# A change to a kernel

A Trainium2 kernel in Tile. Each change is traced through the code before it is run; then its result is given, and at the end why.

## The inputs

From the reference program:

~~~python
D_MODEL = 1024
BATCH = 1
SEQ = 256
DEPTH = 2
GRID_W = 64
CTX_LEN = 256
EPS = 1e-6
N_MOD = 9
MIX_W = D_MODEL
POOL_W = MIX_W // 4
GLA_W = MIX_W // 4
ATT_W = MIX_W // 4
FNET_W = MIX_W - POOL_W - GLA_W - ATT_W
POOL_WINDOWS = (2, 4, 8, 16)
POOL_GW = POOL_W // len(POOL_WINDOWS)
GLA_HEADS = 4
GLA_DV = GLA_W // GLA_HEADS
GLA_DK = GLA_DV // 2
GLA_RANK = 16
GLA_TAU = 16.0
GLA_CHUNK = 64
ATT_HD = 64
ATT_QH = ATT_W // ATT_HD
ATT_KVH = 2
ATT_GROUP = ATT_QH // ATT_KVH
ROPE_FREQS = ATT_HD // 4
ROPE_THETA = 10000.0
Q_BLOCK = 128
FNET_HEADS = 4
FNET_HD = FNET_W // FNET_HEADS
D_FF = 2816
PROJ_SIZES = (POOL_W,
              GLA_HEADS * GLA_DK, GLA_HEADS * GLA_DK, GLA_W, GLA_RANK, GLA_RANK, GLA_W,
              ATT_QH * ATT_HD, ATT_KVH * ATT_HD, ATT_KVH * ATT_HD,
              FNET_W)
D_IN = sum(PROJ_SIZES)
kernel_name = 'hybrid_parallel_group_diffusion_block'
_drawn_inputs = setup_inputs
def setup_inputs(seed: int = 0) -> dict:
    key = jax.random.key(seed)
    ks = jax.random.split(key, 24)
    f32 = jnp.float32
    L, D = DEPTH, D_MODEL
    def nrm(k, shape, s):
        return jax.random.normal(k, shape, f32) * s
    return {
        'x': nrm(ks[0], (BATCH, SEQ, D), 1.0),
        'c': nrm(ks[1], (BATCH, D), 1.0),
        'ctx': nrm(ks[2], (BATCH, CTX_LEN, D), 1.0),
        'c_ctx': nrm(ks[3], (D,), 1.0),
        'w_mod': nrm(ks[4], (L, D, N_MOD * D), 0.5 * D ** -0.5),
        'b_mod': nrm(ks[5], (L, N_MOD * D), 0.01),
        'norm_g': 1.0 + nrm(ks[6], (L, 3, D), 0.02),
        'ffn_wg': nrm(ks[7], (L, 2, D, D_FF), D ** -0.5),
        'ffn_wu': nrm(ks[8], (L, 2, D, D_FF), D ** -0.5),
        'ffn_wd': nrm(ks[9], (L, 2, D_FF, D), D_FF ** -0.5),
        'w_in': nrm(ks[10], (L, D, D_IN), D ** -0.5),
        'w_out': nrm(ks[11], (L, MIX_W, D), MIX_W ** -0.5),
        'pool_w': nrm(ks[12], (L, len(POOL_WINDOWS), POOL_GW, POOL_GW), POOL_GW ** -0.5),
        'pool_scale': 1.0 + nrm(ks[13], (L, POOL_W), 0.1),
        'gla_wa': nrm(ks[14], (L, 2, GLA_RANK, GLA_HEADS * GLA_DK), GLA_RANK ** -0.5),
        'gla_ba': nrm(ks[15], (L, 2, GLA_HEADS * GLA_DK), 0.1),
        'gla_norm': 1.0 + nrm(ks[16], (L, GLA_DV), 0.02),
        'att_qnorm': 1.0 + nrm(ks[17], (L, ATT_HD), 0.02),
        'att_knorm': 1.0 + nrm(ks[18], (L, ATT_HD), 0.02),
        'fnet_w': nrm(ks[19], (L, FNET_W, FNET_W), FNET_W ** -0.5),
        'final_norm': 1.0 + nrm(ks[20], (D,), 0.02),
    }
def setup_inputs(seed=0):
    import zlib
    import numpy as np
    out = dict(_drawn_inputs(seed))
    spreads = {}
    factors = {'b_mod': 4.073,
     'norm_g': 5.725,
     'pool_scale': 2.929,
     'gla_ba': 8.0,
     'gla_norm': 8.0,
     'att_qnorm': 8.0,
     'att_knorm': 8.0,
     'final_norm': 2.955}
    for name, (base, spread) in spreads.items():
        noise = np.random.default_rng([zlib.crc32(name.encode()), seed]).standard_normal(out[name].shape)
        drawn = base * np.exp(spread * noise) if base else spread * noise
        out[name] = __import__('jax').numpy.asarray(drawn.astype(out[name].dtype))
    for name, factor in factors.items():
        out[name] = (out[name] * factor).astype(out[name].dtype)
    return out
~~~

## The kernel

This version passes the check below. Parts that the changes do not touch are left out, as marked.

~~~python
from contextlib import ExitStack
import numpy as np
import concourse.bass as bass
import concourse.tile as tile
from concourse import mybir
from concourse._compat import with_exitstack
F32 = mybir.dt.float32
F32R = mybir.dt.float32r
U8 = mybir.dt.uint8
AF = mybir.ActivationFunctionType
ALU = mybir.AluOpType
AX = mybir.AxisListType
PSUM = bass.MemoryType.PSUM
P = 128
D = 1024
KB = D // P
NL = 256
T = 512
EPS = 1e-6
DFF = 2816
PARTS = ((0, 8), (8, 8), (16, 6))
LEVELS = (64, 32, 16, 8, 4, 2, 1)
CONST_COLS = (("trif", 128), ("trib", 128), ("strf", 128), ("strb", 128), ("hm", 256))
MIXC = sum(n for _, n in CONST_COLS)
def constants():
# ... lines 26 to 33 left out
    mix = np.concatenate([np.asarray(c[n], f64) for n, _ in CONST_COLS], axis=1).astype(np.float32)
    sel = np.zeros((P, 4, P))
    for k in range(4):
        for i in range(32):
            sel[np.arange(4) * 32 + i, k, 32 * k + i] = 1.0
    base = np.concatenate([np.eye(P), sel.reshape(P, 4 * P), np.ones((P, P))], axis=1).astype(np.float32)
    freqs = np.float32(10000.0) ** (-np.arange(16, dtype=np.float32) / np.float32(16))
    tok = np.arange(NL)
    ids = np.stack([(tok // 64).astype(np.float32), (tok % 64).astype(np.float32)], 0)
    d = np.arange(64)
# ... lines 44 to 46 left out
    rope = rope.transpose(2, 0, 1, 3).reshape(P, 256).astype(np.float32)
    n = np.arange(NL)
    an = 2 * np.pi * ((n[:, None] * n[None, :]) % NL) / NL
    sc = 1.0 / np.sqrt(256.0 * 64.0)
    dn = np.concatenate([np.cos(an[:, 0:129]) * sc, np.sin(an[:, 1:128]) * sc], axis=1)
    dn = dn.reshape(2, P, 256).transpose(1, 0, 2).reshape(P, 512)
    m = np.arange(64)
# ... lines 54 to 58 left out
    dft = np.concatenate([dn, dd.reshape(P, 256)], axis=1).astype(np.float32)
    inv = np.zeros((P, 2, NL))
    for blk in range(2):
        for hf in range(2):
            w = (2, 4, 8, 16)[2 * blk + hf]
            lo = np.clip(n - w // 2, 0, NL)
            hi = np.clip(n + w - w // 2, 0, NL)
            inv[64 * hf:64 * hf + 64, blk] = 1.0 / (hi - lo)
    inv = inv.reshape(P, 512).astype(np.float32)
    lm = np.zeros((P, len(LEVELS), P), np.float32)
    for k, s in enumerate(LEVELS):
        lm[:, k] = (p[:, None] // (2 * s) == p[None, :] // (2 * s)) & (p[:, None] // s != p[None, :] // s)
# ... lines 71 to 73 left out
def backbone_kernel(ctx: ExitStack, tc: tile.TileContext, a: dict, out: bass.AP):
    nc = tc.nc
    V, A, TE, SY = nc.vector, nc.scalar, nc.tensor, nc.sync
    cpool = ctx.enter_context(tc.tile_pool(name="cpool", bufs=1))
    wpool = ctx.enter_context(tc.tile_pool(name="wpool", bufs=3))
    npool = ctx.enter_context(tc.tile_pool(name="npool", bufs=1))
    ps = ctx.enter_context(tc.tile_pool(name="ps", bufs=4, space=PSUM))
    uid = [0]
    def nm(s):
        uid[0] += 1
        return f"{s}_{uid[0]}"
    def bank(tag="mm", lab="b"):
        bufs = {"mm": 3, "pa": 2, "sc": 1, "pt": 1, "aux": 1}[tag]
        return ps.tile([P, 512], F32, tag=tag, name=nm(lab), bufs=bufs)
    GQ = nc.gpsimd
    base = cpool.tile([P, 6 * P], F32, name="base")
    ident = base[:, 0:P]
    sel = base[:, P:5 * P].rearrange("p (c q) -> p c q", c=4)
    ones = base[:, 5 * P:6 * P]
    A.dma_start(base[:, 0:P], a["k_base"][:, 0:P])
    mhalf = cpool.tile([P, 8], F32, name="mhalf")
    V.memset(mhalf, -0.5)
    oneb = cpool.tile([P, 1], F32, name="oneb")
    V.memset(oneb, 1.0)
    xT = cpool.tile([P, KB, T], F32, name="xT")
    modT = [cpool.tile([P, 9, KB, 2], F32, name=f"modT{l}") for l in range(2)]
    gsc = [cpool.tile([P, 3, KB, 2], F32, name=f"gsc{l}") for l in range(2)]
    gate = [cpool.tile([P, 2, KB, 2], F32, name=f"gate{l}") for l in range(2)]
    scc = cpool.tile([P, KB, 2], F32, name="scc")
    vt = [cpool.tile([P, P], F32, name=f"vt{i}") for i in range(2)]
    def small_vectors(sp):
        vrow = [sp.tile([P, P], F32, name=f"vrow{l}") for l in range(2)]
        for l in range(2):
            V.memset(vrow[l][96:P, :], 0.0)
        A.dma_start(vrow[0][96:104, :], a["c"].rearrange("o (r q) -> (o r) q", q=P))
        A.dma_start(vrow[0][104:112, :], a["c_ctx"].rearrange("(r q) -> r q", q=P))
        A.dma_start(vrow[0][0:72, :], a["b_mod"][0].rearrange("(r q) -> r q", q=P))
        A.dma_start(vrow[0][72:96, :], a["norm_g"][0].rearrange("g (r q) -> (g r) q", q=P))
        GQ.dma_start(vrow[0][112:120, :], a["final_norm"].rearrange("(r q) -> r q", q=P))
        GQ.dma_start(vrow[1][0:72, :], a["b_mod"][1].rearrange("(r q) -> r q", q=P))
        GQ.dma_start(vrow[1][72:96, :], a["norm_g"][1].rearrange("g (r q) -> (g r) q", q=P))
        GQ.dma_start(vrow[1][96:100, :], a["pool_scale"].rearrange("l (r q) -> (l r) q", q=P))
        GQ.dma_start(base[:, P:], a["k_base"][:, P:])
        for l in range(2):
            pt = bank(("sc", "aux")[l], lab="pt")
            TE.transpose(pt[:, 0:P], vrow[l], ident)
            V.tensor_copy(vt[l], pt[:, 0:P])
        A.activation(scc, vt[0][:, 96:112].rearrange("p (v k) -> p k v", v=2), AF.Silu)
    def load_tokens(sp, tiles):
        n_ = 0
        ss = sp.tile([P, 4], F32, name="ss0")
        junk = sp.tile([P, D], F32, name="junk")
        for s, nmx in ((0, "x"), (1, "ctx")):
            for t in range(2):
                xr = tiles[s][:, t, :]
                SY.dma_start(xr, a[nmx][0, t * P:(t + 1) * P, :])
                A.activation(junk, xr, AF.Square, accum_out=ss[:, 2 * s + t:2 * s + t + 1])
                for hf in range(2):
                    pt = bank(("mm", "pa")[n_ % 2], lab="pt")
                    n_ += 1
                    for k in range(4):
                        TE.transpose(pt[:, k * P:(k + 1) * P], xr[:, (4 * hf + k) * P:(4 * hf + k + 1) * P], ident)
                    c0 = s * NL + t * P
                    V.tensor_copy(xT[:, 4 * hf:4 * hf + 4, c0:c0 + P],
                                  pt.rearrange("p (k q) -> p k q", k=4))
        return ss
    class First:
        def __init__(self, sp):
            self.sp = sp
            self.cp = sp.tile([P, KB, P], F32R, name="cparts")
            V.memset(self.cp.bitcast(F32), 0.0)
            cv = self.cp[:, :, 0:4].rearrange("p k (v h) -> p k v h", h=2)
            A.copy(cv[:, :, :, 0], scc)
            V.tensor_tensor(cv[:, :, :, 1], scc, cv[:, :, :, 0].bitcast(F32), ALU.subtract)
        def load(self, kb):
            raw = rawtile()
            for m in range(2):
                SY.dma_start(raw[:, :, m * P:(m + 1) * P],
                             a["w_mod"][0, :, m * D + kb * P:m * D + (kb + 1) * P].rearrange("(k p) c -> p k c", p=P))
            return raw
        def make(self, kb, raw):
            pm = bank("sc", lab="fm")
            for q in range(2):
                hi = self.sp.tile([P, 4, 256], F32R, tag="mh", name=nm("mh"), bufs=2)
                lo = self.sp.tile([P, 4, 256], F32R, tag="ml", name=nm("ml"), bufs=2)
                A.copy(hi, raw[:, 4 * q:4 * q + 4, :])
                V.tensor_tensor(lo, raw[:, 4 * q:4 * q + 4, :], hi.bitcast(F32), ALU.subtract)
                for k in range(4):
                    cp = self.cp[:, 4 * q + k, :]
                    TE.matmul(pm[:, 0:256], cp, hi[:, k, :], start=(q + k == 0), stop=False)
                    TE.matmul(pm[:, 0:256], cp, lo[:, k, :], start=False, stop=(q == 1 and k == 3))
            mrow = self.sp.tile([4, 256], F32, tag="mrow", name=nm("mrow"), bufs=2)
            A.copy(mrow, pm[0:4, 0:256])
            pt = bank("aux", lab="ft")
            for m in range(2):
                TE.transpose(pt[:, 4 * m:4 * m + 4], mrow[:, m * P:(m + 1) * P], ident[0:4, 0:4])
            msum = self.sp.tile([P, 2, 2], F32, tag="msum", name=nm("msum"), bufs=2)
            V.tensor_reduce(msum.rearrange("p m v -> p (m v)"), pt[:, 0:8].rearrange("p (q h) -> p q h", h=2),
                            axis=AX.X, op=ALU.add)
            bias = vt[0][:, 0:2 * KB].rearrange("p (m k) -> p m k", k=KB)[:, :, kb, None].broadcast_to((P, 2, 2))
            V.tensor_tensor(modT[0][:, 0:2, kb, :], msum, bias, ALU.add)
            V.tensor_scalar(gsc[0][:, 0, kb, :], modT[0][:, 1, kb, :], 1.0, vt[0][:, 72 + kb:73 + kb],
                            op0=ALU.add, op1=ALU.mult)
    ahead = []
    xtra = []
    turn = {"raw": 0, "hi": 0, "y": 0}
    nx = {"raw": 2, "hi": 2}
    def pick(tag, nb, own):
        if own is None:
            turn[tag] += 1
            own = not xtra or turn[tag] % (nb + nx[tag]) < nb
        if own or not xtra:
            return dict(pool=wpool, tag=tag, bufs=nb)
        return dict(pool=xtra[-1], tag="x" + tag, bufs=nx[tag])
    def rawtile(own=None):
        k = pick("raw", 2, own)
        return k.pop("pool").tile([P, 8, 256], F32, name=nm("raw"), **k)
    def wload(src, n, own=None):
        raw = rawtile(own)
        SY.dma_start(raw[:, 0:n, 0:src.shape[1]], src.rearrange("(k p) c -> p k c", p=P))
        return raw
    def wtiles(own=None):
        k = pick("hi", 3, own)
        pool, tag = k.pop("pool"), k.pop("tag")
        return (pool.tile([P, 8, P], F32R, tag=tag, name=nm("hi"), **k),
                pool.tile([P, 8, P], F32R, tag=tag + "l", name=nm("lo"), **k))
    def wsplit(raw, n, c0, own=None, pin=False):
        hi, lo = wtiles(own)
        i0 = A.copy(hi[:, 0:n, :], raw[:, 0:n, c0:c0 + P])
        i1 = V.tensor_tensor(lo[:, 0:n, :], raw[:, 0:n, c0:c0 + P], hi[:, 0:n, :].bitcast(F32), ALU.subtract)
        if pin:
            tc.keep_in_program_order(i0)
            tc.keep_in_program_order(i1)
        return hi, lo
    def ffn_raw(l, i, kind, f2, own=None):
        w = a["ffn_wg" if kind == "g" else "ffn_wu"][l, i]
        return wload(w[:, f2 * 256:f2 * 256 + 256], KB, own)
    def ffn_first(l, i):
        raws = {(k, 0): ffn_raw(l, i, k, 0, True) for k in ("g", "u")}
        return raws, {(k, f): wsplit(raws[k, 0], KB, f * P, True) for k, f in (("g", 0), ("u", 0), ("g", 1))}
    def mix_first(l):
        wi = a["w_in"][l]
        raw_r = wload(wi[:, 768:800], KB, True)
        raw_qk = wload(wi[:, 256:512], KB, True)
        rw = wtiles(True)[0]
        A.copy(rw[:, :, 0:32], raw_r[:, :, 0:32])
        V.tensor_tensor(rw[:, :, 32:64], raw_r[:, :, 0:32], rw[:, :, 0:32].bitcast(F32), ALU.subtract)
        return rw, [wsplit(raw_qk, KB, c, True) for c in (0, P)]
    def mm3(o, whl, ahl, kbs, n, tok0=0, first=True, last=True, k0=0):
        wh, wl = whl
        ah, al = ahl
        for q, kb in enumerate(kbs):
            st = first and q == 0
            sp_ = last and q == len(kbs) - 1
            mh = ah[:, k0 + kb, tok0:tok0 + n]
            TE.matmul(o, wh[:, kb, :], mh, start=st, stop=False)
            TE.matmul(o, wh[:, kb, :], al[:, k0 + kb, tok0:tok0 + n], start=False, stop=False)
            TE.matmul(o, wl[:, kb, :], mh, start=False, stop=sp_)
    def mod_finish(l, m0, m1, nv=2):
        for m in range(m0, m1):
            if m in (1, 4, 7):
                g = m // 3
                V.scalar_tensor_tensor(gsc[l][:, g, :, 0:nv], modT[l][:, m, :, 0:nv], 1.0,
                                       vt[l][:, 72 + 8 * g:80 + 8 * g, None].broadcast_to((P, KB, nv)),
                                       op0=ALU.add, op1=ALU.mult)
            if m in (2, 8):
                V.tensor_scalar_mul(gate[l][:, m // 6, :, 0:nv], modT[l][:, m, :, 0:nv], 0.5)
    class Mods:
        def __init__(self, pool, l, m0, m1):
            self.pool, self.l, self.m0, self.m1 = pool, l, m0, m1
            self.red = pool.tile([P, 9, 2, 32], F32, tag=f"red{m0}", name=nm("red"))
            self.steps = self._steps()
        def nvec(self, m):
            return 1 if self.l == 1 and m >= 5 else 2
        def _steps(self):
            l = self.l
            for m in range(self.m0, self.m1):
                nv = self.nvec(m)
                acc = [self.pool.tile([P, D], F32, tag=f"acc{v}", name=nm("acc")) for v in range(nv)]
                for kb in range(KB):
                    wm = self.pool.tile([P, D], F32, tag="wmb", name=nm("wmb"), bufs=2)
                    SY.dma_start(wm, a["w_mod"][l, kb * P:(kb + 1) * P, m * D:(m + 1) * D])
                    for v in range(nv):
                        if kb == 0:
                            ins = V.tensor_scalar_mul(acc[v], wm, scc[:, kb, v:v + 1])
                        else:
                            ins = V.scalar_tensor_tensor(acc[v], wm, scc[:, kb, v:v + 1], acc[v],
                                                         op0=ALU.mult, op1=ALU.add)
                        if v == 0:
# ... lines 263 to 265 left out
                for v in range(nv):
                    tr = self.pool.tile([P, D], F32, tag="tr", name=nm("tr"))
                    V.transpose(tr, acc[v])
                    V.tensor_reduce(self.red[:, m, v, :], tr.rearrange("p (b j) -> p b j", j=32),
                                    axis=AX.X, op=ALU.add)
                yield
            groups = [(self.m0, self.m1, self.nvec(self.m0))]
            for g0, g1, nv in groups:
                pt = bank(("sc", "pt", "aux")[uid[0] % 3], lab="pt")
                n = (g1 - g0) * nv * KB
                for m in range(g0, g1):
                    for c in range(4):
                        o = (m - g0) * nv * KB
                        TE.matmul(pt[:, o:o + nv * KB],
                                  sel[:, c, :],
                                  self.red[:, m, 0:nv].rearrange("p v (k c) -> p v k c", c=4)[:, :, :, c],
                                  start=(c == 0), stop=(c == 3))
                V.tensor_tensor(modT[l][:, g0:g1, :, 0:nv],
                                pt[:, 0:n].rearrange("p (m v k) -> p m k v", v=nv, k=KB),
                                vt[l][:, g0 * KB:g1 * KB].rearrange("p (m k) -> p m k", k=KB)[:, :, :, None]
                                .broadcast_to((P, g1 - g0, KB, nv)), ALU.add)
                mod_finish(l, g0, g1, nv)
            yield
        def run(self, n=1):
            for _ in range(n):
                if next(self.steps, "end") == "end":
                    return False
            return True
    def rsqrt(out, ps, tmp, scale):
        n = out.shape[-1]
        V.tensor_scalar(tmp, ps, scale, EPS, op0=ALU.mult, op1=ALU.add)
        nc.gpsimd.tensor_tensor(out, tmp, mhalf[:, 0:n], ALU.pow)
    class Stats:
        def __init__(self, S):
            self.S, self.n = S, len(S) * NL
            self.acc = npool.tile([P, T], F32, tag="ssacc", name=nm("ssacc"))
            self.sq = None
            self.pb = {}
            self.rr = {}
        def add(self, kb, s=None):
            c = slice(0, self.n) if s is None else slice(s * NL, (s + 1) * NL)
            if kb == 0:
                A.activation(self.acc[:, c], xT[:, kb, c], AF.Square)
                return
            if kb < KB - 1:
                sq = npool.tile([P, T], F32, tag="sq", name=nm("sq"))
# ... lines 312 to 314 left out
            if self.sq is None:
                self.sq = npool.tile([P, T], F32, tag="sqz", name=nm("sqz"))
            A.activation(self.sq[:, c], xT[:, kb, c], AF.Square)
        def fin(self, s, bc=True):
            pt = bank("sc", lab="ss")
            for k in range(2):
                c = slice((2 * s + k) * P, (2 * s + k + 1) * P)
                TE.matmul(pt[:, k:k + 1], self.acc[:, c], ones[:, 0:1], start=True, stop=False)
                TE.matmul(pt[:, k:k + 1], self.sq[:, c], ones[:, 0:1], start=False, stop=True)
            self.spread(s, pt[:, 0:2], bc)
        def spread(self, s, ss, bc=True, pb=None):
            ms = npool.tile([P, 2], F32, tag="ms", name=nm("ms"), bufs=2)
            rr = npool.tile([P, 2], F32, tag="rr", name=nm("rr"), bufs=2)
            rsqrt(rr, ss, ms, 1.0 / D)
            self.rr[s] = rr
            if not bc:
                return
            dg = npool.tile([P, 2, P], F32, tag="dg", name=nm("dg"))
            for k in range(2):
                V.tensor_scalar_mul(dg[:, k, :], ident, rr[:, k:k + 1])
            pb = bank(("pt", "aux")[s], lab="pb")[:, 0:NL] if pb is None else pb[:, s * NL:(s + 1) * NL]
            TE.matmul(pb, ones, dg.rearrange("p t q -> p (t q)"), start=True, stop=True)
            self.pb[s] = pb
    def adaln_kb(st, l, g, msh, xhl, s, kb):
        xh, xl = xhl
        c = slice(s * NL, (s + 1) * NL)
        tt = npool.tile([P, NL], F32, tag="tt", name=nm("tt"), bufs=3)
        V.scalar_tensor_tensor(tt, xT[:, kb, c], gsc[l][:, g, kb, s:s + 1], st.pb[s],
                               op0=ALU.mult, op1=ALU.mult)
        sh = modT[l][:, msh, kb, s:s + 1]
        A.activation(xh[:, kb, c], tt, AF.Identity, bias=sh)
        V.scalar_tensor_tensor(xl[:, kb, c], tt, sh, xh[:, kb, c].bitcast(F32), op0=ALU.add, op1=ALU.subtract)
    def xtiles():
        return tuple(npool.tile([P, KB, T], F32R, tag=x, name=nm(x)) for x in ("xh", "xl"))
    def adaln(st, l, g, msh):
        xhl = xtiles()
        for s in st.S:
            for kb in range(KB):
                adaln_kb(st, l, g, msh, xhl, s, kb)
        return xhl
    def residual(o, m, gt, s):
        c = slice(s * NL, (s + 1) * NL)
        V.scalar_tensor_tensor(xT[:, m, c], o[:, c], gt[:, m, s:s + 1], xT[:, m, c], op0=ALU.mult, op1=ALU.add)
    def down(m_raw, nk, order, yhl, gt, S, new, bg=(), nxt=None, done=lambda m: None):
        n = len(S) * NL
        for mp in range(0, KB, 2):
            last = mp == KB - 2 and new is not None
            rd = m_raw(mp, False if last else None)
            if not last:
                for j in range(2):
# ... lines 365 to 367 left out
                    for s in S:
                        residual(po, m, gt, s)
                    if new is not None:
                        new.add(m)
                        done(m)
                    for f in bg:
                        f()
                continue
            ws = [wsplit(rd, nk, j * P, False) for j in range(2)]
            if nxt:
                ahead.append(nxt())
            pos = [bank(("mm", "pa")[j], lab="po") for j in range(2)]
            for s in S:
                for j in range(2):
                    mm3(pos[j][:, s * NL:(s + 1) * NL], ws[j], yhl, order, NL, tok0=s * NL)
                    residual(pos[j], mp + j, gt, s)
                    new.add(mp + j, s)
                    done(mp + j)
                new.fin(s, bc=new.bc)
    def group_kb(outs, ahl, kb, c):
        ah, al = ahl
        for o, (wh, wl) in outs:
            TE.matmul(o[:, c], wh[:, kb, :], ah[:, kb, c], start=(kb == 0), stop=False)
            TE.matmul(o[:, c], wh[:, kb, :], al[:, kb, c], start=False, stop=False)
            TE.matmul(o[:, c], wl[:, kb, :], ah[:, kb, c], start=False, stop=(kb == KB - 1))
    def group(outs, ahl, S):
        for s in S:
            for kb in range(KB):
                group_kb(outs, ahl, kb, slice(s * NL, (s + 1) * NL))
    def half_ffn(l, i, S, st, mods_at=None, done=None, nxt=None):
        n = len(S) * NL
        new = None
        if st is not None:
            xhl = adaln(st, l, 2 * i, 6 * i)
        with tc.tile_pool(name=nm("ffn"), bufs=2) as fp:
            xtra.append(fp)
            raws, pre, early = {}, {}, {}
            boot = st is None
            if ahead:
                raws, first3 = ahead.pop()
            def chunk(kind, f, own=None):
                if (kind, f) in early:
                    return early.pop((kind, f))
                key = kind, f // 2
                if key not in raws:
                    raws[key] = ffn_raw(l, i, kind, f // 2, own)
                return wsplit(raws[key], KB, (f % 2) * P, own, pin=own is False or boot and f < 2)
            def pbank(kind):
                return bank("mm" if kind == "g" else "pa", lab="p" + kind)
            def hidden():
                return (fp.tile([P, 8, T], F32R, tag="hh", name=nm("hh"), bufs=1),
                        fp.tile([P, 8, T], F32R, tag="hl", name=nm("hl"), bufs=1))
            if st is None:
                xt = [fp.tile([P, 2, D], F32, tag=x, name=nm("xt"), bufs=1) for x in ("hh", "hl")]
                with tc.tile_pool(name="start", bufs=1) as sp:
                    small_vectors(sp)
                    ss = load_tokens(sp, xt)
                    st = Stats(S)
                    pb = bank("pt", lab="pb")
                    for s in S:
                        st.spread(s, ss[:, 2 * s:2 * s + 2], pb=pb)
                    xhl = xtiles()
                    first = First(sp)
                    raw = first.load(0)
                    first.make(0, raw)
                    for key in (("g", 0), ("u", 0), ("g", 1), ("u", 1), ("g", 2)):
                        pre[key] = (pbank(key[0]), chunk(*key))
                    for kb in range(KB):
                        for s in S:
                            adaln_kb(st, l, 0, 0, xhl, s, kb)
                        if kb + 1 < KB:
                            first.make(kb + 1, first.load(kb + 1))
                        group_kb(pre.values(), xhl, kb, slice(0, n))
            else:
                for key in (("g", 0), ("u", 0), ("g", 1)):
                    pre[key] = (pbank(key[0]), first3[key])
                group(pre.values(), xhl, S)
                for key in (("u", 1), ("g", 2)):
                    early[key] = chunk(*key, own=False)
                raws["u", 1] = ffn_raw(l, i, "u", 1, False)
                turn.update(hi=-1, raw=-1)
            mp_ = tc.tile_pool(name=nm("mods"), bufs=1)
            bga, bgb, flush = mods_at(mp_.__enter__()) if mods_at else ((), (), lambda: None)
            for f0, nf in PARTS:
                hh, hl = hidden()
                for j in range(nf):
                    pb = {}
                    for kind in ("g", "u"):
                        key = kind, f0 + j
                        if key in pre:
                            pb[kind] = pre[key][0]
                        else:
                            pb[kind] = pbank(kind)
                            mm3(pb[kind][:, 0:n], chunk(*key), xhl, range(KB), n)
                    sg = fp.tile([P, T], F32, tag="sg", name=nm("sg"))
                    hf = fp.tile([P, T], F32, tag="hf", name=nm("hf"))
                    A.activation(sg[:, 0:n], pb["g"][:, 0:n], AF.Silu)
                    V.tensor_tensor(hf[:, 0:n], pb["u"][:, 0:n], sg[:, 0:n], ALU.mult)
                    A.copy(hh[:, j, 0:n], hf[:, 0:n])
                    V.tensor_tensor(hl[:, j, 0:n], hf[:, 0:n], hh[:, j, 0:n].bitcast(F32), ALU.subtract)
                    for b in bga:
                        b()
                if f0 + nf == DFF // P:
                    new = Stats(S)
                    new.bc = done is None
                    flush()
                def rdn(mp, own):
                    return wload(a["ffn_wd"][l, i][f0 * P:(f0 + nf) * P, mp * P:(mp + 2) * P], nf, own)
                down(rdn, nf, range(nf), (hh, hl), gate[l][:, i], S, new, bgb, nxt, done or (lambda m: None))
            if mods_at:
                mp_.__exit__(None, None, None)
            xtra.pop()
        return new
    def mixer(l, st):
        co = l == 0
        NQ = T if co else NL
        S = (0, 1) if co else (0,)
        TL = (0, 1, 2, 3) if co else (0, 1)
        NT = len(TL)
# ... lines 487 to 489 left out
        def pool_(name):
            return ms.enter_context(tc.tile_pool(name=nm(name), bufs=1))
        fp, pp, ap_, gp = pool_("fnet"), pool_("pool"), pool_("att"), pool_("gp")
        mix = gp.tile([P, MIXC], F32, name=nm("mix"))
        SY.dma_start(mix, a["k_mix"])
# ... lines 495 to 498 left out
        lm = gp.tile([P, len(LEVELS) * P], U8, name=nm("lm"))
        lf = gp.tile([P, 2, T], F32, tag="E", name=nm("lf"), bufs=2)
        lfv = lf.rearrange("p a b -> p (a b)")[:, 0:len(LEVELS) * P]
        SY.dma_start(lfv, a["k_lm"])
        V.tensor_copy(lm, lfv)
        rows = gp.tile([P, 3, 64], F32, name=nm("rows"))
        for k, nme in enumerate(("gla_norm", "att_qnorm", "att_knorm")):
            SY.dma_start(rows[:, k, :], a[nme][l][None, :].broadcast_to((P, 64)))
        rT = gp.tile([65, T], F32, tag="E", name=nm("rT"), bufs=2)
        waug = gp.tile([65, 256], F32, name=nm("waug"))
# ... lines 509 to 513 left out
        SY.dma_start(waug[64:65, :], a["gla_ba"][l:l + 1].rearrange("o d c -> o (d c)"))
        def proj_fm(raw, c0, dst_cb, n=T):
            o = bank(lab="pfm")
            mm3(o[:, 0:n], wsplit(raw, KB, c0), xhl, range(KB), n)
            dst_cb(o)
        def proj_tm(raw, dst_cb, tiles):
            ws = []
            for j in range(2):
                hi, lo = wtiles()
                hi = hi.rearrange("p k c -> p (k c)").rearrange("p (k c) -> p k c", c=256)
                lo = lo.rearrange("p k c -> p (k c)").rearrange("p (k c) -> p k c", c=256)
                A.copy(hi, raw[:, 4 * j:4 * j + 4, :])
                V.tensor_tensor(lo, raw[:, 4 * j:4 * j + 4, :], hi.bitcast(F32), ALU.subtract)
                ws.append((hi, lo))
            for t in tiles:
                o = bank(lab="ptm")
                oo = o[:, 0:256]
                ts = slice(t * P, (t + 1) * P)
                for kb in range(KB):
                    wh, wl = ws[kb // 4]
                    k = kb % 4
                    TE.matmul(oo, xh[:, kb, ts], wh[:, k, :], start=(kb == 0), stop=False)
                    TE.matmul(oo, xh[:, kb, ts], wl[:, k, :], start=False, stop=False)
                    TE.matmul(oo, xl[:, kb, ts], wh[:, k, :], start=False, stop=(kb == KB - 1))
                dst_cb(t, o)
                yield
        qk = gp.tile([P, 2, T], F32, name=nm("qk"))
# ... lines 541 to 544 left out
        for s in (0, 1):
            c = slice(s * NL, (s + 1) * NL)
            for kb in range(KB):
                if kb:
                    TE.matmul(pr_[0:32, c], rw[:, kb, 0:32], xl[:, kb, c], start=False, stop=False)
                TE.matmul(pr_[0:64, c], rw[:, kb, 0:64], xh[:, kb, c], start=(kb == 0), stop=(kb == KB - 1))
                if not kb:
                    TE.matmul(pr_[0:32, c], rw[:, kb, 0:32], xl[:, kb, c], start=False, stop=False)
                group_kb(pre, xhl, kb, c)
        A.copy(rT[0:64, :], pr_[0:64, :])
        A.mul(q_[:, 0:NQ], pre[0][0][:, 0:NQ], 32.0 ** -0.5)
        A.copy(k_, pre[1][0])
        gt = []
        for t2 in range(2):
            pz = bank("pa", lab="pz")
            for k in range(2):
                t = 2 * t2 + k
                TE.matmul(pz[:, k * 256:k * 256 + 256], rT[:, t * P:(t + 1) * P], waug, start=True, stop=True)
            e = gp.tile([P, 2, 256], F32, tag="AT", name=nm("e"), bufs=4)
            ef = e.rearrange("p t c -> p (t c)")
# ... lines 565 to 569 left out
        def gtile(t, d):
            return gt[t // 2][:, t % 2, d * P:(d + 1) * P]
        bfb = gp.tile([P, 2, T], F32, name=nm("bfb"))
# ... lines 573 to 578 left out
        dec = gp.tile([P, 2, 4], F32, name=nm("dec"))
# ... lines 580 to 584 left out
        ktm = gp.tile([P, 4, P], F32, tag="og", name=nm("ktm"))
        A.copy(ktm.rearrange("p t c -> p (t c)"), pk)
        ORD = ((2, 3, 0), (3, 2, 1))
        Sst = [[None] * 3 for _ in range(2)]
        kxs = []
        for d in range(2):
# ... lines 591 to 594 left out
            kx = gp.tile([P, 3, P], F32, tag="kx", name=nm("kx"), bufs=2)
# ... lines 596 to 599 left out
        v_ = gp.tile([P, 4, 256], F32, name=nm("v"))
        def states(d):
            for k, t in enumerate(ORD[d]):
                pu = bank(lab="pus")
                TE.matmul(pu[:, 0:256], kxs[d][:, k], v_[:, t, :], start=True, stop=True)
                sn = gp.tile([P, 256], F32, tag=f"S{d}{k}", name=nm("S"))
                V.tensor_tensor(sn, pu[:, 0:256], cm["hm"], ALU.mult)
                if k:
                    V.scalar_tensor_tensor(sn, Sst[d][k - 1], dec[:, d, t:t + 1], sn, op0=ALU.mult, op1=ALU.add)
                Sst[d][k] = sn
        rope = ap_.tile([P, 2, 2, 64], F32, name=nm("rope"))
        SY.dma_start(rope.rearrange("p a t d -> p (a t d)"), a["k_rope"])
        vK = ap_.tile([P, 4, P], F32, name=nm("vK"))
        xqk = ap_.tile([P, 4, 6, 64], F32, name=nm("xqk"))
        qkT = ap_.tile([P, 3, T], F32, name=nm("qkT"))
        msq = ap_.tile([P, 4, 2, 6], F32, name=nm("msq"))
        def prep(t, o, h0, nh):
            x = xqk[:, t, h0:h0 + nh]
            ov = o[:, 0:nh * 64].rearrange("p (h d) -> p h d", d=64)
            sq = ap_.tile([P, 4, 64], F32, tag="t1", name=nm("sq"), bufs=2)[:, 0:nh]
# ... lines 620 to 630 left out
            if t < 2:
                t1 = ap_.tile([P, 4, 64], F32, tag="t1", name=nm("t1"), bufs=2)[:, 0:nh]
# ... lines 633 to 647 left out
        def kv_cb(t, o):
            prep(t, o, 4, 2)
            A.copy(vK[:, t, :], o[:, P:256])
        AT = {}
        def scores(kt, qt, merge):
            for h in range(4):
                pa = bank("pa", lab="pa")
                hp = slice(32 * h, 32 * h + 32)
                for t in TL:
                    c = slice(t * P, (t + 1) * P)
                    TE.matmul(pa[:, c], kt[hp, c], qt[hp, c], start=True, stop=True, tile_position=(32 * h, 0))
                merge(h, pa)
                yield
        def level_operands(li):
            s = LEVELS[li]
            E = gp.tile([P, 2, T], F32, tag="E", name=nm("E"), bufs=2)
            qt, kt = E[:, 0], E[:, 1]
            def vw(x):
                return x[:, 0:NQ].rearrange("p (b h s) -> p b h s", h=2, s=s)
            nb = NQ // (2 * s)
            F, B, Q, K = vw(bf), vw(bb), vw(qt), vw(kt)
# ... lines 669 to 682 left out
        def levels():
            for h in range(4):
                AT[h] = gp.tile([P, 4, P], F32, tag="AT", name=nm("AT"), bufs=4)
# ... lines 686 to 696 left out
        mg = gp.tile([P, 4, 2, 4], F32, name=nm("mg"))
        def outputs():
            qe = gp.tile([P, 2, T], F32, tag="E", name=nm("qe"), bufs=2)
# ... lines 700 to 703 left out
            for t in TL:
# ... lines 705 to 712 left out
                if t % 2:
                    sq = ap_.tile([P, 4, 64], F32, tag="t1", name=nm("sq"), bufs=2)
                else:
                    sq = gp.tile([P, 4, 64], F32, tag="kx", name=nm("sq"), bufs=2)
# ... lines 717 to 724 left out
        def unit(t, h):
# ... lines 726 to 732 left out
            mx = ap_.tile([P, 4], F32, tag="mx", name=nm("mx"), bufs=4)
            V.tensor_reduce(mx[:, 0:1], sc[:, 0:nn], axis=AX.X, op=ALU.max)
            V.tensor_scalar_mul(mx[:, 1:2], mx[:, 0:1], -0.125)
            pr = ap_.tile([P, T], F32, tag="pr", name=nm("pr"), bufs=3)
# ... lines 737 to 741 left out
            pT = ap_.tile([P, T], F32, tag="pT", name=nm("pT"), bufs=2)
# ... lines 743 to 748 left out
        def run(g):
            for _ in g:
                pass
        def drive(*streams):
            st_ = [[0, n, g] for g, n in streams]
            while st_:
                e = min(st_, key=lambda e: (e[0] + 0.5) / e[1])
                e[0] += 1
                if next(e[2], "end") == "end":
                    st_.remove(e)
# ... lines 759 to 761 left out
        def att_units():
            for t in TL:
                for h in range(4):
                    unit(t, h)
                    if yhl and later:
                        k = later.pop(0)
                        to_fm(yatt[:, k], 4, k)
                    yield
                later.append(t)
        PADW = 272
        up = pp.tile([P, 2, 2, PADW], F32, name=nm("up"))
        u_ = fp.tile([P, 4, 256], F32, name=nm("u"))
        og_ = []
        def dense():
# ... lines 776 to 779 left out
            og = gp.tile([P, 4, 256], F32, tag="og", name=nm("og"))
# ... lines 781 to 796 left out
        def ysplit_tiles():
            if not yhl:
                yhl.extend(npool.tile([P, KB, T], F32R, tag=x, name=nm("y")) for x in ("xh", "xl"))
            return yhl
        def to_fm(src, blk0, t):
            yh, yl = ysplit_tiles()
            turn["y"] += 1
            pt = bank(("aux", "sc", "pt")[turn["y"] % 3], lab="pty")
            c = slice(t * P, (t + 1) * P)
            for j in range(2):
                TE.transpose(pt[:, j * P:(j + 1) * P], src[:, j * P:(j + 1) * P], ident)
            pv = pt[:, 0:256].rearrange("p (j q) -> p j q", j=2)
            A.copy(yh[:, blk0:blk0 + 2, c], pv)
            V.tensor_tensor(yl[:, blk0:blk0 + 2, c], pv, yh[:, blk0:blk0 + 2, c].bitcast(F32), ALU.subtract)
        def ysplit(blk, src, c=slice(0, NQ)):
            yh, yl = ysplit_tiles()
            A.copy(yh[:, blk, c], src)
            V.tensor_tensor(yl[:, blk, c], src, yh[:, blk, c].bitcast(F32), ALU.subtract)
        def pool():
            inv = pp.tile([P, 2, NL], F32, name=nm("inv"))
            SY.dma_start(inv.rearrange("p a c -> p (a c)"), a["k_inv"])
            pw = pp.tile([P, 2, P], F32, name=nm("pw"))
# ... lines 819 to 822 left out
            Z = slice(0, len(S))
            lo_, hi_, al_ = slice(0, 64), slice(64, P), slice(0, P)
            for j in range(2):
                sa = pp.tile([P, 2, PADW], F32, tag="sa", name=nm("sa"))
                sb = pp.tile([P, 2, PADW], F32, tag="sb", name=nm("sb"))
                def addsh(o, i, pr, r0, r1, d0, d1):
                    V.tensor_tensor(o[pr, Z, r0:r1], i[pr, Z, r0 + d0:r1 + d0], i[pr, Z, r0 + d1:r1 + d1], ALU.add)
# ... lines 830 to 836 left out
                ml = pp.tile([P, 2, NL], F32, tag="ml", name=nm("ml"))
# ... lines 838 to 849 left out
        def fnet():
            dn = fp.tile([P, 2, 256], F32, name=nm("dn"))
            SY.dma_start(dn.rearrange("p t c -> p (t c)"), a["k_dft"][:, 0:512])
            df = fp.tile([P, 2, 512], F32, tag="ab", name=nm("df"))
# ... lines 854 to 857 left out
            wz = fp.tile([P, 2, 2, 256], F32, name=nm("wz"))
# ... lines 859 to 864 left out
            ab = fp.tile([P, 2, 2, 256], F32, tag="ab", name=nm("ab"))
            for s in S:
# ... lines 867 to 873 left out
                for m in range(2):
# ... lines 875 to 879 left out
                    y2 = fp.tile([P, 127], F32, tag="y2", name=nm("y2"))
                    yy = fp.tile([P, NL], F32, tag="yy", name=nm("yy"))
# ... lines 882 to 895 left out
        with tc.tile_pool(name=nm("wout"), bufs=1) as xp:
# ... lines 897 to 902 left out
        def at(pool):
            q = [Mods(pool, *j) for j in jobs]
            def f(n):
                acc = [0.0]
                def g():
                    acc[0] += n
                    while acc[0] >= 1:
                        acc[0] -= 1
                        while q and not q[0].run():
                            q.pop(0)
                return g
            return [f(ra)], [f(rb)], f(1000)
# ... lines 915 to 921 left out
    def finish(m):
        V.tensor_scalar_mul(xT[:, m, NL:T], xT[:, m, 0:NL], vt[0][:, 112 + m:113 + m])
        for t in range(2):
            key = t, m // 4
            if key not in fin:
                fin[key] = bank((("pt", "aux"), ("mm", "pa"))[m // 4][t], lab="pt")
            if m != 4:
                for k in (4, 5) if m == 5 else (m,):
                    TE.transpose(fin[key][:, k % 4 * P:k % 4 * P + P], xT[:, k, NL + t * P:NL + (t + 1) * P], ident)
    st = half_ffn(1, 1, (0,), st, done=finish)
    with tc.tile_pool(name="fin", bufs=1) as fp:
        for hf in range(2):
            for t in range(2):
                o = fp.tile([P, 512], F32, name=nm("o"))
# ... lines 936 to 940 left out
_INS = ['x', 'c', 'ctx', 'c_ctx', 'w_mod', 'b_mod', 'norm_g', 'ffn_wg', 'ffn_wu', 'ffn_wd', 'w_in', 'w_out',
        'pool_w', 'pool_scale', 'gla_wa', 'gla_ba', 'gla_norm', 'att_qnorm', 'att_knorm', 'fnet_w', 'final_norm']
_OUTS = [((1, 256, 1024), 'float32')]
def kernel(**inputs):
# ... lines 945 to 950 left out
    for name, v in feed.items():
        arrays[f"in_{name}_dram"] = v
        args[name] = nc.dram_tensor(f"in_{name}_dram", v.shape, mybir.dt.from_np(v.dtype), kind="ExternalInput").ap()
    outs = [nc.dram_tensor(f"out_{i}_dram", shape, mybir.dt.from_np(np.dtype(dt)), kind="ExternalOutput").ap()
# ... lines 955 to 960 left out
~~~

## The check

Each version is built for the chip and then run in the instruction-level simulator with its race detector on. The run must end, and the outputs must be finite and agree with the reference within bounds. A version can fail by a data race, a semaphore race, a deadlock, NaN or inf, wrong values, a read of memory that it has not written, or a refusal by the build. The simulator fills memory that was never written with NaN and refuses most reads of bytes that still belong to an earlier tile. Tile gives a tile its slot at its first write; tiles of one tag take their slots in the order in which the code first writes them, while other ready work may be reordered; a deadlock over slots is found when the kernel is built.

## Change 1, to the kernel above

~~~diff
--- before.py
+++ after.py
@@ -101,15 +101,20 @@
     gate = [cpool.tile([P, 2, KB, 2], F32, name=f"gate{l}") for l in range(2)]
     scc = cpool.tile([P, KB, 2], F32, name="scc")
     vt = [cpool.tile([P, P], F32, name=f"vt{i}") for i in range(2)]
+    def conditioning(sp):
+        crow = sp.tile([16, P], F32, name="crow")
+        A.dma_start(crow[0:8, :], a["c"].rearrange("o (r q) -> (o r) q", q=P))
+        A.dma_start(crow[8:16, :], a["c_ctx"].rearrange("(r q) -> r q", q=P))
+        pt = bank("aux", lab="pt")
+        TE.transpose(pt[:, 0:16], crow, ident[0:16, 0:16])
+        A.activation(scc, pt[:, 0:16].rearrange("p (v k) -> p k v", v=2), AF.Silu)
     def small_vectors(sp):
         vrow = [sp.tile([P, P], F32, name=f"vrow{l}") for l in range(2)]
         for l in range(2):
             V.memset(vrow[l][96:P, :], 0.0)
-        A.dma_start(vrow[0][96:104, :], a["c"].rearrange("o (r q) -> (o r) q", q=P))
-        A.dma_start(vrow[0][104:112, :], a["c_ctx"].rearrange("(r q) -> r q", q=P))
         A.dma_start(vrow[0][0:72, :], a["b_mod"][0].rearrange("(r q) -> r q", q=P))
         A.dma_start(vrow[0][72:96, :], a["norm_g"][0].rearrange("g (r q) -> (g r) q", q=P))
-        GQ.dma_start(vrow[0][112:120, :], a["final_norm"].rearrange("(r q) -> r q", q=P))
+        A.dma_start(vrow[0][112:120, :], a["final_norm"].rearrange("(r q) -> r q", q=P))
         GQ.dma_start(vrow[1][0:72, :], a["b_mod"][1].rearrange("(r q) -> r q", q=P))
         GQ.dma_start(vrow[1][72:96, :], a["norm_g"][1].rearrange("g (r q) -> (g r) q", q=P))
         GQ.dma_start(vrow[1][96:100, :], a["pool_scale"].rearrange("l (r q) -> (l r) q", q=P))
@@ -118,14 +123,13 @@
             pt = bank(("sc", "aux")[l], lab="pt")
             TE.transpose(pt[:, 0:P], vrow[l], ident)
             V.tensor_copy(vt[l], pt[:, 0:P])
-        A.activation(scc, vt[0][:, 96:112].rearrange("p (v k) -> p k v", v=2), AF.Silu)
     def load_tokens(sp, tiles):
         n_ = 0
         ss = sp.tile([P, 4], F32, name="ss0")
         junk = sp.tile([P, D], F32, name="junk")
         for s, nmx in ((0, "x"), (1, "ctx")):
             for t in range(2):
-                xr = tiles[s][:, t, :]
+                xr = tiles[:, 2 * s + t, :]
                 SY.dma_start(xr, a[nmx][0, t * P:(t + 1) * P, :])
                 A.activation(junk, xr, AF.Square, accum_out=ss[:, 2 * s + t:2 * s + t + 1])
                 for hf in range(2):
@@ -138,21 +142,23 @@
                                   pt.rearrange("p (k q) -> p k q", k=4))
         return ss
     class First:
-        def __init__(self, sp):
-            self.sp = sp
+        def __init__(self, sp, raws):
+            self.sp, self.raws = sp, raws
             self.cp = sp.tile([P, KB, P], F32R, name="cparts")
             V.memset(self.cp.bitcast(F32), 0.0)
             cv = self.cp[:, :, 0:4].rearrange("p k (v h) -> p k v h", h=2)
             A.copy(cv[:, :, :, 0], scc)
             V.tensor_tensor(cv[:, :, :, 1], scc, cv[:, :, :, 0].bitcast(F32), ALU.subtract)
         def load(self, kb):
-            raw = rawtile()
+            raw = self.raws[kb // 2 % 2][:, kb % 2]
             for m in range(2):
                 SY.dma_start(raw[:, :, m * P:(m + 1) * P],
                              a["w_mod"][0, :, m * D + kb * P:m * D + (kb + 1) * P].rearrange("(k p) c -> p k c", p=P))
             return raw
         def make(self, kb, raw):
-            pm = bank("sc", lab="fm")
+            if kb % 2 == 0:
+                self.fm = bank("sc", lab="fm")
+            pm = self.fm[:, kb % 2 * 256:kb % 2 * 256 + 256]
             for q in range(2):
                 hi = self.sp.tile([P, 4, 256], F32R, tag="mh", name=nm("mh"), bufs=2)
                 lo = self.sp.tile([P, 4, 256], F32R, tag="ml", name=nm("ml"), bufs=2)
@@ -160,10 +166,10 @@
                 V.tensor_tensor(lo, raw[:, 4 * q:4 * q + 4, :], hi.bitcast(F32), ALU.subtract)
                 for k in range(4):
                     cp = self.cp[:, 4 * q + k, :]
-                    TE.matmul(pm[:, 0:256], cp, hi[:, k, :], start=(q + k == 0), stop=False)
-                    TE.matmul(pm[:, 0:256], cp, lo[:, k, :], start=False, stop=(q == 1 and k == 3))
+                    TE.matmul(pm, cp, hi[:, k, :], start=(q + k == 0), stop=False)
+                    TE.matmul(pm, cp, lo[:, k, :], start=False, stop=(q == 1 and k == 3))
             mrow = self.sp.tile([4, 256], F32, tag="mrow", name=nm("mrow"), bufs=2)
-            A.copy(mrow, pm[0:4, 0:256])
+            A.copy(mrow, pm[0:4, :])
             pt = bank("aux", lab="ft")
             for m in range(2):
                 TE.transpose(pt[:, 4 * m:4 * m + 4], mrow[:, m * P:(m + 1) * P], ident[0:4, 0:4])
@@ -273,13 +279,10 @@
             for g0, g1, nv in groups:
                 pt = bank(("sc", "pt", "aux")[uid[0] % 3], lab="pt")
                 n = (g1 - g0) * nv * KB
-                for m in range(g0, g1):
-                    for c in range(4):
-                        o = (m - g0) * nv * KB
-                        TE.matmul(pt[:, o:o + nv * KB],
-                                  sel[:, c, :],
-                                  self.red[:, m, 0:nv].rearrange("p v (k c) -> p v k c", c=4)[:, :, :, c],
-                                  start=(c == 0), stop=(c == 3))
+                for c in range(4):
+                    TE.matmul(pt[:, 0:n], sel[:, c, :],
+                              self.red[:, g0:g1, 0:nv].rearrange("p m v (k c) -> p m v k c", c=4)[:, :, :, :, c],
+                              start=(c == 0), stop=(c == 3))
                 V.tensor_tensor(modT[l][:, g0:g1, :, 0:nv],
                                 pt[:, 0:n].rearrange("p (m v k) -> p m k v", v=nv, k=KB),
                                 vt[l][:, g0 * KB:g1 * KB].rearrange("p (m k) -> p m k", k=KB)[:, :, :, None]
@@ -329,11 +332,9 @@
             self.rr[s] = rr
             if not bc:
                 return
-            dg = npool.tile([P, 2, P], F32, tag="dg", name=nm("dg"))
+            pb = bank(("pt", "aux")[s], lab="pb")[:, 0:NL] if pb is None else pb[:, s * NL:(s + 1) * NL]
             for k in range(2):
-                V.tensor_scalar_mul(dg[:, k, :], ident, rr[:, k:k + 1])
-            pb = bank(("pt", "aux")[s], lab="pb")[:, 0:NL] if pb is None else pb[:, s * NL:(s + 1) * NL]
-            TE.matmul(pb, ones, dg.rearrange("p t q -> p (t q)"), start=True, stop=True)
+                TE.matmul(pb[:, k * P:(k + 1) * P], rr[:, k:k + 1].broadcast_to((P, P)), ident, start=True, stop=True)
             self.pb[s] = pb
     def adaln_kb(st, l, g, msh, xhl, s, kb):
         xh, xl = xhl
@@ -418,25 +419,31 @@
                 return (fp.tile([P, 8, T], F32R, tag="hh", name=nm("hh"), bufs=1),
                         fp.tile([P, 8, T], F32R, tag="hl", name=nm("hl"), bufs=1))
             if st is None:
-                xt = [fp.tile([P, 2, D], F32, tag=x, name=nm("xt"), bufs=1) for x in ("hh", "hl")]
+                big = [fp.tile([P, 4 * D], F32, tag=x, name=nm("big"), bufs=1) for x in ("hh", "hl")]
                 with tc.tile_pool(name="start", bufs=1) as sp:
+                    conditioning(sp)
+                    first = First(sp, [x.rearrange("p (b k c) -> p b k c", b=2, c=256) for x in (big[1], big[0])])
+                    raw = [first.load(0)]
+                    ss = load_tokens(sp, big[0].rearrange("p (t c) -> p t c", c=D))
+                    first.make(0, raw[0])
                     small_vectors(sp)
-                    ss = load_tokens(sp, xt)
                     st = Stats(S)
                     pb = bank("pt", lab="pb")
                     for s in S:
                         st.spread(s, ss[:, 2 * s:2 * s + 2], pb=pb)
                     xhl = xtiles()
-                    first = First(sp)
-                    raw = first.load(0)
-                    first.make(0, raw)
-                    for key in (("g", 0), ("u", 0), ("g", 1), ("u", 1), ("g", 2)):
+                    for key in (("g", 0), ("g", 1), ("u", 0), ("u", 1), ("g", 2)):
                         pre[key] = (pbank(key[0]), chunk(*key))
+                        if key in (("g", 1), ("u", 1), ("g", 2)):
+                            raw.append(first.load(len(raw)))
+                    first.make(1, raw[1])
                     for kb in range(KB):
                         for s in S:
                             adaln_kb(st, l, 0, 0, xhl, s, kb)
-                        if kb + 1 < KB:
-                            first.make(kb + 1, first.load(kb + 1))
+                        if kb + 2 < KB:
+                            if len(raw) < KB:
+                                raw.append(first.load(len(raw)))
+                            first.make(kb + 2, raw[kb + 2])
                         group_kb(pre.values(), xhl, kb, slice(0, n))
             else:
                 for key in (("g", 0), ("u", 0), ("g", 1)):
~~~

### Trace

1. The hunks, in order.
   - New `conditioning(sp)`: tile `crow` [16,128] in pool "start", two loads on the scalar queue, one transpose into an "aux" bank, then Silu into `scc`.
   - `small_vectors`: loses the c and c_ctx rows and the Silu. `final_norm` moves to the scalar queue.
   - `load_tokens`: indexes one tile as `tiles[:, 2*s+t, :]`.
   - `First`: takes `raws`. `load` fills views of "hh"/"hl" storage. `make` keeps one "sc" bank for an even and an odd kb, 256 columns each.
   - `Mods._steps`: one matmul per c over `pt[:, 0:n]`, instead of one per (m, c).
   - `spread`: `dg` goes. A broadcast `rr` column is the stationary operand and `ident` the moving one.
   - `half_ffn` boot: order becomes conditioning, First, load(0), load_tokens, make(0), small_vectors, Stats/spread, chunks with loads, make(1), then the loop with make(kb+2).

2. `conditioning`. `crow[0:8]` and `crow[8:16]` are both loaded, so all 16 rows are written. `ident[0:16, 0:16]` comes from the earlier `A.dma_start(base[:, 0:P], ...)`. The output `pt[:, 0:16]` is [128,16]; column v*8+k maps through `(v k) -> p k v` to `scc` [P,8,2]. The old columns 96:112 held the same order. `scc` is therefore written before `First.__init__` reads it.

3. `small_vectors` rows. The memset covers rows 96:128 of both `vrow`; rows 0:72 and 72:96 are loaded, and 112:120 is overwritten by `final_norm`. Are rows 96:112 of `vrow[0]` unwritten now? They hold the memset zero, and `vt[0][:, 96:112]` has no printed reader left. This place is sound.

4. Token tile. `big[0]` is [P, 4096], viewed as 4 tiles of 1024 columns, and indices 2*s+t run 0..3. Each tile is loaded before its Square and its transposes. The per-partition bytes are 16 KiB, equal to `[P,8,T]` F32R in "hh", so the tags do not grow.

5. Raw buffers. `raws[0]` is `big[1]` and `raws[1]` is `big[0]`. Each is rearranged to [P,2,8,256], so a load fills 8 by 256 in two halves of 128 columns.
   - kb 0,1 use `big[1]` halves 0,1; kb 2,3 use `big[0]`; kb 4,5 use `big[1]` again; kb 6,7 use `big[0]`.
   - After the chunks, `raw` holds loads 0..3. Loads 1, 2 and 3 follow keys (g,1), (u,1) and (g,2).
   - Load 2 overwrites tokens 0 and 1 in `big[0]`. Their reads, Square and transposes, stand earlier in the code, so tracked write-after-read edges order it.
   - At loop kb=0, `len(raw)` is 4, so load(4) overwrites `big[1]` half 0. Its reader make(0) is earlier in the code. At kb=1, load(5) overwrites the data of make(1), also earlier.
   - At kb=3, load(7) goes to `big[0]` half 1, last read by make(3), issued at kb=1. At kb=4 and 5, make(6) and make(7) read loads 6 and 7. The indices match to the end.

6. Shared "sc" bank. make(0) writes `fm` columns 0:256 and make(1) columns 256:512. The start of make(1) clears the written bits of the bank, as the Trainium skill's PSUM page states. Does that damage the group of kb 0? It finished with stop and is not accumulated further; its data stays. The numbers survive.

7. Slot of "sc". `small_vectors` takes `bank("sc")` for l=0 between make(0) and make(1), and "sc" has one buffer. The transposed vector tile is first written only after `fm` is released, and `fm` has accesses in make(1). Is this a cycle? The matmuls of make(1) need `cp`, `raw[1]`, and `mh`/`ml` slots freed by make(0). The copy to `mrow` uses one of two slots. None of these needs `vt`. The transposes of make(1) and its bias add come after `fm` is dead. The data graph can be satisfied if the scheduler lets the later matmuls of `fm` overtake the blocked transpose. This is a schedule risk, not a demonstrated cycle.

8. `vt` in make(0). The unchanged tail of `make` has `bias = vt[0][:, 0:2 * KB]...[:, :, kb, None]`, then `V.tensor_tensor(modT[0][:, 0:2, kb, :], msum, bias, ALU.add)`, then `V.tensor_scalar(gsc[0][:, 0, kb, :], ..., vt[0][:, 72 + kb:73 + kb], ...)`. Who has written `vt[0]` by then?
   - The tile is created by `vt = [cpool.tile(...)]`, with no memset.
   - Its printed writer is `V.tensor_copy(vt[l], pt[:, 0:P])` inside `small_vectors`.
   - Boot order in the new code is `first.make(0, raw[0])`, next line `small_vectors(sp)`.
   - `conditioning` writes only `crow`, a bank and `scc`; `First.__init__` writes `cp`; `load_tokens` writes the token tile, banks, `ss`, `junk` and `xT`.
   So for kb=0, columns 0 and 8 (bias) and 72 (gain) are read before any write. Dependencies follow trace order: the later copy becomes a write after these reads, and nothing makes the reads wait for it. In the old order `small_vectors` stood first.

9. Could reordering rescue step 8? A read recorded before a write holds the write back, so the copy into `vt[0]` must come after both reads. The fault is present on every schedule. make(1) onward stands after `small_vectors` and reads proper data.

10. `Mods` matmul. Output columns 0:n with n = (g1-g0)*nv*8, moving operand [P, m, v, k] of the same count and order as `(m v k)`. With nine m and nv=2, n is at most 144, inside 512. `red` is written for every m and v in the group. One start clears the bank and the whole range accumulates together.

11. `spread`. The stationary operand is [128,128] with every column equal to rr; the product with `ident` gives rr[n] on each output row, which is what ones times diag(rr) gave. The step of 0 lies in the free dimension. Each k writes 128 separate columns as a complete group, so clearing bits between them is harmless. `rr` is written by `rsqrt` before.

12. Weighing. The single-buffer "sc" arrangement of step 7 is a possible stall only. The read of `vt[0]` in make(0) is certain and occurs in the first modulation column. Since simulator memory there is NaN or unclaimed, the forecast is a rejected read of unwritten memory, ahead of any NaN that would spread through `modT` and `gsc`. A build refusal or a slot deadlock remains the alternative.

Verdict before the run: it reads memory that it has not written, or goes out of bounds (chance of passing: 3 in 100).

### Result

The version read memory that it had not written, or went out of bounds.

~~~text
RuntimeError: Attempt to read data for sbuf tensor vt0_81 (id: 17) accessed memory that's uninitialized
~~~

## Trying a fix

Step 8 found this fault: `vt0_81` is `vt[0]`, read by the tail of `first.make(0, raw[0])` one line before `small_vectors(sp)` fills it. The repair must record that copy before those reads; swapping the two calls suffices. Later readers already follow it.

~~~diff
--- before.py
+++ after.py
@@ -426,6 +426,6 @@
                     raw = [first.load(0)]
                     ss = load_tokens(sp, big[0].rearrange("p (t c) -> p t c", c=D))
+                    small_vectors(sp)
                     first.make(0, raw[0])
-                    small_vectors(sp)
                     st = Stats(S)
                     pb = bank("pt", lab="pb")
~~~

The copy into `vt[0]` now precedes the bias and gain reads in the code, so those reads wait for it. The swap also takes the `small_vectors` use of "sc" out from between make(0) and make(1), which removes the stall of step 7. No tile is added, so the space total stays. What remains is a second fault in the reused "hh" and "hl" storage or the new slot order, which the first fault could have hidden; neither shows on recounting. Chance of passing: 86 in 100.

The patched version passed the check.

The run confirms that the swap cures the fault: the reads of `vt[0]` now wait for the copy. It does not show what a chip does, as the patched version was not run on one, and it tests no other hunk alone. The patch gives up an overlap: `fm` shares the one "sc" buffer, so the matmuls of make(0) now wait for the `vt[0]` copy too. Another place to mend is a call of `small_vectors(sp)` ahead of `First`.

## Why change 1 failed

The rule comes from the check's own terms and the code order: for most reads, a tile must be written by an instruction that stands before its first read, since a write traced later is ordered behind that read and no wait can supply the data. Before the change, `small_vectors(sp)` stood first in the block and protected the same reads.

A chip would be harmed too (not run). `modT[0][:, 0:2, 0, :]` and `gsc[0][:, 0, 0, :]` would be built from leftover SBUF bytes, and `adaln_kb` uses both.

The trace in hindsight. Steps 8 and 9 decided it and hold.

Step 10's "`red` is written for every m and v in the group" rests on left-out lines: `jobs` is not printed, and for l=1 `nvec` drops to 1 from m=5 while the group uses `nvec(self.m0)`.

Step 7 left a slot stall open over "sc". The failing run ended in a simulated read, so the build had finished and found no slot deadlock. The patched version lacks that doubt, because its `small_vectors` uses "sc" before `fm` exists. Step 12's remaining build refusal is settled likewise.

To carry over. When a change calls a consumer earlier, list every tensor that the consumer reads, its unchanged lines included, and find the writer of each in the new call order. Here the matmul inputs had moved ahead but the bias and gain vectors had not.
